# A change to a kernel

A Trainium2 kernel in Tile. Each change is traced through the code before it is run; then its result is given, and at the end why.

## The inputs

From the reference program:

~~~python
D_MODEL = 1024
BATCH = 1
SEQ = 1024
DEPTH = 2
N_MIXERS = 2
N_MLSTM_LAYERS = (DEPTH + 1) // 2
N_CONV_LAYERS = DEPTH // 2
MLSTM_INNER = 2 * D_MODEL
MLSTM_HEADS = 4
MLSTM_HEAD_DIM = MLSTM_INNER // MLSTM_HEADS
QKV_BLOCK = 4
MLSTM_CONV = 4
CHUNK = 64
CONF_KERNEL = 31
D_FF = 2816
FFN_CONV = 3
EPS = 1e-6
kernel_name = "hybrid_mlstm_conformer_convffn_adaln"
_first_inputs = setup_inputs
_narrow_inputs = setup_inputs
~~~

The reference program's inputs, by name, type and shape:

~~~text
x: float32 [1, 1024, 1024]
c: float32 [1, 1024]
ada_w: float32 [2, 1024, 6144]
ada_b: float32 [2, 6144]
norm_mix_g: float32 [2, 1024]
norm_ffn_g: float32 [2, 1024]
final_g: float32 [1024]
mlstm_w_up: float32 [1, 1024, 4096]
mlstm_conv_w: float32 [1, 4, 2048]
mlstm_conv_b: float32 [1, 2048]
mlstm_wq: float32 [1, 512, 4, 4]
mlstm_wk: float32 [1, 512, 4, 4]
mlstm_wv: float32 [1, 512, 4, 4]
mlstm_w_if: float32 [1, 6144, 8]
mlstm_b_if: float32 [1, 8]
mlstm_ln_w: float32 [1, 2048]
mlstm_skip: float32 [1, 2048]
mlstm_w_down: float32 [1, 2048, 1024]
conf_w_pw1: float32 [1, 1024, 2048]
conf_b_pw1: float32 [1, 2048]
conf_dw_w: float32 [1, 31, 1024]
conf_dw_b: float32 [1, 1024]
conf_ln_g: float32 [1, 1024]
conf_ln_b: float32 [1, 1024]
conf_w_pw2: float32 [1, 1024, 1024]
conf_b_pw2: float32 [1, 1024]
ffn_w_up: float32 [2, 1024, 5632]
ffn_conv_w: float32 [2, 3, 5632]
ffn_conv_b: float32 [2, 5632]
ffn_w_down: float32 [2, 2816, 1024]
~~~

## The kernel

This version passes the check below. Parts that the changes do not touch are left out, as marked.

~~~python
from contextlib import ExitStack
from itertools import chain
import concourse.bass as bass
import concourse.tile as tile
from concourse import mybir
from concourse._compat import with_exitstack
F32 = mybir.dt.float32
F32R = mybir.dt.float32r
AF = mybir.ActivationFunctionType
ALU = mybir.AluOpType
PSUM = bass.MemoryType.PSUM
DRAM = bass.MemoryType.DRAM
P = 128
D = 1024
S = 1024
DEPTH = 2
KB = D // P
HS = 512
NHALF = S // HS
INNER = 2048
IB = INNER // P
HEADS = 4
CB = IB // HEADS
DH = INNER // HEADS
NJ = S // P
FF = 2816
FB = FF // P
MK = 4
CK = 31
FK = 3
# ... lines 31 to 66 left out
PE_HALF = (6, 7)
PARTS = 6
# ... lines 69 to 72 left out
def trunk(ctx, tc, a):
    nc = tc.nc
    v, sc, gp, pe = nc.vector, nc.scalar, nc.gpsimd, nc.tensor
    dma = nc.sync.dma_start
    main = ctx.enter_context(tc.tile_pool(name="main", bufs=1))
    hpool = ctx.enter_context(tc.tile_pool(name="hpool", bufs=16))
    wpool = ctx.enter_context(tc.tile_pool(name="wpool", bufs=3))
    tpool = ctx.enter_context(tc.tile_pool(name="tpool", bufs=4))
    psum = ctx.enter_context(tc.tile_pool(name="psum", bufs=8, space=PSUM))
    dpool = ctx.enter_context(tc.tile_pool(name="dpool", bufs=1, space=DRAM))
    def phase(name, bufs=1, side=None):
        return tc.tile_pool(name=name, bufs=bufs, side=side, reuse_waits="tile")
    uid = [0]
    def nm(s):
        uid[0] += 1
        return f"{s}_{uid[0]}"
    def ps(shape=(P, HS)):
        return psum.tile(list(shape), F32, tag="ps", name=nm("ps"), padded_shape=[P, HS])
    def t512(dt=F32, tag="t512"):
        return tpool.tile([P, HS], dt, tag=tag, name=nm(tag))
    par = main.tile([P, NPAR], F32, name="par")
    dma(par, a["par"])
    def pv(name, *idx):
        o, w = PAR[name]
        i = 0
        dims = {
            "ada_b": (DEPTH, 48),
            "gmix": (DEPTH, KB),
            "gffn": (DEPTH, KB),
            "mcw": (MK, IB),
            "fcw": (DEPTH, FK, 2 * FB),
            "fcb": (DEPTH, 2 * FB),
            "dww": (CK, KB),
        }.get(name, (w,))
        for n, k in zip(dims, idx):
            i = i * n + k
        left = 1
        for n in dims[len(idx):]:
            left *= n
            i *= n
        return par[:, o + i : o + i + left]
# ... lines 114 to 127 left out
    ada_ = []
    def raw_tile(pool=wpool, bufs=3):
        return pool.tile([P, 1024], F32, tag="raw", name=nm("raw"), bufs=bufs)
    def ada_block(layer, b):
        crep, pool, bufs = ada_
        w = pool.tile([P, D], F32, tag="ada", name=nm("ada"), bufs=bufs)
        dma(w, a["ada"][layer, b])
        v.scalar_tensor_tensor(w, w, 1.0, crep, ALU.mult, ALU.mult, accum_out=mod[:, layer, b : b + 1])
        v.tensor_tensor(mod[:, layer, b : b + 1], mod[:, layer, b : b + 1], pv("ada_b", layer, b), ALU.add)
    def scale_of(layer, which, k0, k1):
        g = pv("gmix" if which == 0 else "gffn", layer)
        b = 24 * which + 8
        v.scalar_tensor_tensor(
            sclA[:, layer, which, k0:k1], mod[:, layer, b + k0 : b + k1], 1.0, g[:, k0:k1], ALU.add, ALU.mult
        )
    def ada_part(layer, part):
        for k in range(KB):
            ada_block(layer, 8 * part + k)
        if part in (1, 4):
            scale_of(layer, part // 3, 0, KB)
# ... lines 148 to 161 stand in the diff
    PASS = ((0, 0), (0, 1), (1, 0))
    def proj_k(o, w, acts, k, nk):
        tiles, n = w
        t, c = tiles[k // n], k % n * P
        for n, (i, j) in enumerate(PASS):
            pe.matmul(
                o,
# ... lines 169 to 180 left out
        sc.activation(r, total, AF.Sqrt, scale=1.0 / D, bias=epst)
        v.reciprocal(r, r)
        return r
    def operand(pool):
        return pool.tile([P, 2, HS], F32R, tag="h", name=nm("h"))
    def htile():
# ... lines 187 to 189 left out
    class Norm:
        PARTS = HALVES
        def __init__(self, x, layer, which):
            self.x, self.layer, self.which = x, layer, which
            self.acts = [[], []]
            self.r = [None] * len(self.PARTS)
            self.squared = [0] * len(self.PARTS)
        def affine(self, k):
            layer, which = self.layer, self.which
            b = 24 * which + k
            return sclA[:, layer, which, k : k + 1], mod[:, layer, b : b + 1]
        def square(self, h, k):
            c0, c1 = self.PARTS[h]
# ... lines 203 to 211 left out
        def stats(self, h):
            if self.r[h] is None:
                for k in range(self.squared[h], KB):
                    self.square(h, k)
                c0, c1 = self.PARTS[h]
# ... lines 217 to 229 left out
    class FfnNorm(Norm):
        def __init__(self, layer):
            super().__init__(x_[0], layer, 1)
            self.spill = dpool.tile([P, KB, S], F32, name=nm("x_d"))
# ... lines 234 to 280 left out
    class FinalNorm(Norm):
        PARTS = LAST
        def __init__(self):
            super().__init__(x_[0], 0, 0)
        def square(self, h, k):
            super().square(h, k)
            c0, c1 = self.PARTS[h]
            xs = self.x[:, k, c0:c1]
            sc.activation(xs, xs, AF.Identity, scale=pv("gfin")[:, k : k + 1])
        def apply(self, h, k):
            c0, c1 = self.PARTS[h]
# ... lines 292 to 296 left out
    def follow(make):
        def step(h, m):
            if (h, m) == (0, 0):
                norms.append(make())
            norm = norms[-1]
            if h == 0:
                return
            if m == 0:
                for k in range(norm.squared[h - 1], KB):
                    norm.square(h - 1, k)
            elif m == 1:
                norm.stats(h - 1)
            if m:
                for k in range(norm.squared[h], m + 1):
                    norm.square(h, k)
            if 1 <= m <= KB // 2:
                norm.apply(h - 1, 2 * m - 2)
                norm.apply(h - 1, 2 * m - 1)
        return step
    class Ready:
        def __init__(self, make, then):
            self.acts = [[], []]
            self.make, self.then = make, then
# ... lines 320 to 324 left out
    class Weights:
        def __init__(self, srcs):
            self.srcs = list(srcs)
            self.tiles = []
        def load(self, n, **kw):
            while len(self.tiles) < min(n, len(self.srcs)):
                self.tiles.append(load_weight(self.srcs[len(self.tiles)], **kw))
        def get(self, i):
            self.load(i + 2)
            return self.tiles[i]
    SKEW = 3
    def up_stream(ws, src, n, lead=3, both=False):
        ws.load(lead)
        first = [ws.tiles[i] for i in range(lead)]
# ... lines 339 to 377 left out
    def conv_tile(pool, nk):
        u = pool.tile([P, nk - 1 + S], F32, tag="u", name=nm("u"), bufs=3)
        gp.memset(u[:, : nk - 1], 0.0)
        return u
    def causal_conv(pool, u, o, h, taps, bias, nk, bufs):
        c0 = h * HS
        sc.copy(u[:, nk - 1 + c0 : nk - 1 + c0 + HS], o)
        c = pool.tile([P, HS], F32, tag="c", name=nm("c"), bufs=bufs)
        sc.activation(c, o, AF.Identity, scale=taps[nk - 1], bias=bias)
        for i in range(nk - 2, -1, -1):
            v.scalar_tensor_tensor(c, u[:, i + c0 : i + c0 + HS], taps[i], c, ALU.mult, ALU.add)
        return c
# ... lines 390 to 403 stand in the diff
                pe.matmul(
                    o,
                    w[:, i, k * P : (k + 1) * P],
# ... lines 407 to 456 stand in the diff
            self.p_d, self.hx = p_d, hx
            self.free, self.places, self.right = [], [{}], [None]
        def take(self):
            pool = self.free.pop(0)
            return operand(pool), pool
        def add(self, n=-1):
            self.places.append({name: [] for name in self.FORMS})
            self.right.append({name: [] for name in self.FORMS})
        def release(self, name):
            self.free += self.places[-2].pop(name)
            right = self.right[-1]
            while len(self.free) >= len(self.FORMS) and len(right["t4"]) < CHUNK // 2:
                self.forms(CHUNK * (len(self.right) - 2) + 2 * len(right["t4"]))
        def forms(self, j):
# ... lines 471 to 473 left out
            b11, b12, b21, b22 = (r[i][:, h * HS : (h + 1) * HS] for i in range(2) for h in range(2))
            def form(name, src):
                t, place = self.take()
                split(src, t[:, 0], t[:, 1])
                self.right[-1][name].append(t)
                self.places[-1][name].append(place)
# ... lines 480 to 492 left out
    HALF = KB // 2
    CHUNK = 8
    REST = FB - 2 * CHUNK
    def ffn(layer, normed, following, side, other):
        p_d = [dpool.tile([P, S], F32, name=nm("p_d")) for _ in range(FB)]
        with ExitStack() as es_h:
            hx = es_h.enter_context(phase(nm("hx"), 3 * HALF, side=side))
            ops = Operands(p_d, hx)
            with ExitStack() as es_u:
                ux = es_u.enter_context(phase(nm("ux"), side=side))
                down = ffn_up(layer, normed, p_d, hx, ux, es_u, other, ops)
            open_x(other)
            for k in range(KB):
# ... lines 506 to 544 stand in the diff
        at = lambda k, h: x[:, k, h * HS : (h + 1) * HS]
        for name in ("t1", "t3", "b22", "t2", "t4"):
            right[name] = []
        def form(name, src, take):
            t = take()
            split(src, t[:, 0], t[:, 1])
            right[name].append(t)
        def sub(out, p, q):
            v.tensor_tensor(out, p, q, ALU.subtract)
        def group(n):
            for k in range(HALF):
                if n == 0:
                    normed.plain(1, k)
                    sub(at(k, 0), at(k, 1), at(k, 0))
                    form("t1", at(k, 0), near)
                elif n == 1:
                    normed.plain(1, HALF + k)
                    sub(at(k, 1), at(HALF + k, 1), at(k, 1))
                    form("t3", at(k, 1), near)
                elif n == 2:
                    form("b22", at(HALF + k, 1), far)
                    sub(at(HALF + k, 1), at(HALF + k, 1), at(k, 0))
                    form("t2", at(HALF + k, 1), far)
                elif n == 3:
# ... lines 569 to 664 stand in the diff
    def ffn_down(layer, forms, p_d, ops, following, other):
        x = x_[0]
# ... lines 667 to 673 stand in the diff
                r = raw_tile()[:, :HS]
                dma(r, p_d[j][:, h * HS : (h + 1) * HS])
                t, _ = ops.take()
                split(r, t[:, 0], t[:, 1])
                acts[h].append(t)
            ws = Weights([a["fdownP"][layer, m] for m in range(KB)])
            place = lambda: ops.take()[0]
            lead = 3
            for c in range(2):
                right = ops.right[-1]
                if c == 0:
                    ops.add()
                s = Seven(forms, right, CHUNK // 2)
                s.banks[:4] = [ps() for _ in range(4)]
                for k in range(CHUNK // 2):
                    for q in range(4):
                        w, b = PRODUCTS[q]
                        t = getattr(s.forms, w)
                        for y, (i, z) in enumerate(PASS):
                            pe.matmul(
                                s.banks[q],
                                t[:, i, k * P : (k + 1) * P],
                                right[b][k][:, z, :],
                                start=k == 0 and y == 0,
                                stop=k == CHUNK // 2 - 1 and y == 2,
                            )
# ... lines 700 to 744 stand in the diff
                for i in range(lead):
                    proj_k(os[i], ws.tiles[i], acts[0], k, REST)
            for h, (c0, c1) in enumerate(LAST if layer == DEPTH - 1 else HALVES):
                for m in range(KB):
                    ws.load(m + 3, take=place)
                    w = ws.tiles[m]
                    at = c0 % HS
                    o = os[m] if not h and m < lead else proj(w, [t[:, :, at : at + c1 - c0] for t in acts[c0 // HS]])
                    residual(o, gate(m), m, c0)
                    following(h, m)
                    if not h and m >= 1 and len(acts[1]) < REST:
                        last(1)
    def mlstm(normed, x0, keep, k1, es1, es_x0):
        xc_d = [dpool.tile([P, S], F32, name=f"xc_d{j}") for j in range(IB)]
        sz_d = [dpool.tile([P, S], F32, name=f"sz_d{j}") for j in range(IB)]
        hn_d = [dpool.tile([P, S], F32, name=f"hn_d{j}") for j in range(IB)]
        v_d = [dpool.tile([NJ, P, DH], F32, name=f"v_d{h}") for h in range(HEADS)]
        rows_d = dpool.tile([2, HEADS, S], F32, name="rows_d")
        if True:
            m4 = keep.tile([P, 2, IB, 4], F32, name="m4")
            biases = keep.tile([P, HEADS, NJ, NJ], F32, name="biases")
            vmean = keep.tile([P, HEADS, NJ], F32, name="vmean")
            mask4 = cv("mask4")
            g2 = k1.tile([P, IB, 9], F32, name="g2")
            g1r = k1.tile([P, 2, IB, 8], F32R, name="g1r")
            gst = [k1.tile([P, P], F32R, name=f"gst{i}") for i in range(2)]
            for g in gst:
                gp.memset(g.bitcast(F32), 0.0)
            grow = k1.tile([16, S], F32, name="grow")
# ... lines 774 to 780 stand in the diff
            with phase("m0", 1) as mp:
                wxt = mp.tile([P, IB * 4 * 4 + 3 * IB * 8 * 4], F32, name="wxt")
                dma(wxt, a["wx"])
                wkx = wxt[:, : IB * 16].rearrange("p (j i o) -> p j i o", j=IB, i=4)
                wif = [
                    wxt[:, IB * 16 + n * IB * 32 : IB * 16 + (n + 1) * IB * 32].rearrange(
                        "p (j g o) -> p j g o", j=IB, g=8
# ... lines 788 to 790 left out
                wq = pv("wq").rearrange("p (j o) -> p j o", j=IB)
                wv = pv("wv").rearrange("p (j o) -> p j o", j=IB)
# ... lines 793 to 798 left out
                g1 = mp.tile([P, IB, 8], F32, name="g1", bufs=1)
# ... lines 800 to 816 left out
            with ExitStack() as es_z:
                es_u = ExitStack()
                mp = es_u.enter_context(phase("m1", 2))
# ... lines 820 to 865 left out
                right = {}
                def form(name, p, q, take, engine):
                    right[name] = []
                    for x, y in zip(right[p], right[q]):
                        t = take()
                        d, lo = t512(), t[:, 1]
                        v.tensor_tensor(d, x[:, 0].bitcast(F32), y[:, 0].bitcast(F32), ALU.subtract)
                        engine.tensor_tensor(lo, x[:, 1].bitcast(F32), y[:, 1].bitcast(F32), ALU.subtract)
                        v.tensor_tensor(d, d, lo.bitcast(F32), ALU.add)
                        split(d, t[:, 0], t[:, 1])
                        right[name].append(t)
# ... lines 877 to 882 left out
                for i, h, o in stream:
# ... lines 884 to 887 left out
                    taps = [pv("mcw", t, i) for t in range(MK)]
# ... lines 889 to 891 left out
                    xr = mp.tile([P, 2, HS], F32R, tag="xr", name=nm("xr"), bufs=4)
                    split(xc, xr[:, 0], xr[:, 1])
                    xrs[i].append(xr)
                    if h == NHALF - 1:
                        dma(xc_d[i], xcs[i])
                        adas(ADAX)
                        if i:
                            post(i - 1, us.pop(i - 1), xcs.pop(i - 1), xrs.pop(i - 1))
                        if i == T1_AT:
                            right.update(b11=B[0][:HALF], b21=B[0][HALF:], b12=B[1][:HALF], b22=B[1][HALF:])
                            zt = es_z.enter_context(phase("zt", HALF, side="right"))
# ... lines 903 to 954 stand in the diff
                tp = es_z.enter_context(phase("z3", 2 * HALF))
# ... lines 956 to 962 stand in the diff
                    for J in range(NJ):
                        pe.matmul(
                            og[:, J * 8 : (J + 1) * 8],
                            grow[:, J * P : (J + 1) * P],
                            cv("sel16")[:16],
                            start=True,
                            stop=True,
# ... lines 970 to 978 left out
                    R = HEADS * NJ
# ... lines 980 to 1031 left out
                    kt = gpool.tile([1, HEADS, NJ * NJ], F32, name="kt", bufs=1)
                    v.memset(kt, 0.0)
                    for d in range(1, NJ):
                        n = NJ - d
                        step = NJ + 1
                        dst = kt[:, :, d : d + step * (n - 1) + 1 : step]
                        src = kt[:, :, d - 1 : d - 1 + step * (n - 1) + 1 : step]
# ... lines 1039 to 1048 left out
                    at = gpool.tile([P, R], F32, name="gat", bufs=1)
                    oa = ps()
                    pe.transpose(oa[:, :R], A, ident[:R, :R])
                    v.tensor_copy(at, oa[:, :R])
                    v.tensor_tensor(
                        biases.rearrange("p h i j -> p (h i) j"),
                        ok[:, : HEADS * NJ * NJ].rearrange("p (r j) -> p r j", j=NJ),
                        at.rearrange("p (r u) -> p r u", u=1).broadcast_to([P, R, NJ]),
                        ALU.add,
                    )
                far = lambda: operand(tp)
# ... lines 1060 to 1097 stand in the diff
                scale_of(1, 0, 0, KB)
                scale_of(1, 1, 0, KB)
            es1.close()
            with phase("m2", 2) as mp, phase("m2w", 2) as wp:
                spilled = (hn_d, xc_d, sz_d)
                early = {}
                def tail(n):
                    early[n, 0] = gated(n, 0, spilled, htile())
                    early[n, 1] = gated(n, 1, spilled, htile())
                finish = attention(mp, wp, xc_d, v_d, hn_d, rows_d, m4, biases, vmean, tail)
# ... lines 1108 to 1114 stand in the diff
    def attention(mp, wp, xc_d, v_d, hn_d, rows_d, m4, biases, vmean, tail):
        mask4 = cv("mask4")
        nJ = HS // P
        heads, units = {}, {}
        def load_keys(hd):
            xr, ms = [], []
            for cc in range(CB):
                j = hd * CB + cc
                m = mp.tile([P, 2, P], F32R, tag="ms", name=nm("ms"), bufs=4)
                for i in range(2):
                    gp.tensor_tensor(
# ... lines 1126 to 1130 left out
                ms.append(m)
                r = raw_tile()
                dma(r, xc_d[j])
                ts = [htile() for _ in range(NHALF)]
                for h, t in enumerate(ts):
                    split(r[:, h * HS : (h + 1) * HS], t[:, 0], t[:, 1])
                xr.append(ts)
            heads[hd] = [xr, ms, None]
        def load_values(hd):
            vr = []
            for I2 in range(NJ // 2):
# ... lines 1142 to 1150 stand in the diff
                    vr.append(t)
            heads[hd][2] = vr
        def queries(hd, hf):
            xr, ms, _ = heads[hd]
            c0 = hf * HS
            mr = mp.tile([P, HS], F32, tag="mr", name=nm("mr"))
            dma(mr, rows_d[0, hd : hd + 1, c0 : c0 + HS].broadcast_to([P, HS]))
            grep = mp.tile([P, HS], F32, tag="grep", name=nm("grep"))
            dma(grep, rows_d[1, hd : hd + 1, c0 : c0 + HS].broadcast_to([P, HS]))
            mdg = wp.tile([P, nJ, P], F32, tag="mdg", name=nm("mdg"))
            gp.tensor_tensor(
# ... lines 1162 to 1178 left out
        def scores(hd, hf, I):
# ... lines 1180 to 1195 left out
            for J in range(vlo // P, nJ):
                Jg = nJ * hf + J
                src = un["mdg"][:, J, :] if Jg == I else un["mr"][:, J * P : (J + 1) * P]
# ... lines 1199 to 1213 left out
        def values(hd, hf, I):
            vr = heads[hd][2]
            un = units[hd, hf]
            _, tlo = span(hf, I)
# ... lines 1218 to 1229 left out
        def evacuate(hd, hf):
            un = units[hd, hf]
            sq = un["sq"] = t512()
            un["nsb"] = []
            for cc in range(CB):
                t = wp.tile([P, HS], F32, tag="nsb", name=nm("nsb"), bufs=4)
                sc.copy(t, un["num"][cc])
                un["nsb"].append(t)
                s = sq if cc == 0 else t512()
                sc.activation(s, t, AF.Square)
                if cc:
                    v.tensor_tensor(sq, sq, s, ALU.add)
# ... lines 1242 to 1264 left out
        done = None
        for n in range(len(items) + LAG):
# ... lines 1267 to 1278 left out
            if n >= LAG:
                hd, hf, I = items[n - LAG]
                values(hd, hf, I)
                if done:
                    finish(*done)
                    done = None
                if I == nJ * (hf + 1) - 1:
                    evacuate(hd, hf)
                    done = (hd, hf)
        return lambda: finish(*done)
    def gated(j, h, spilled, t):
        hn_d, xc_d, sz_d = spilled
# ... lines 1291 to 1297 left out
        sc.activation(xc, xc, AF.Identity, scale=pv("skip", j))
# ... lines 1299 to 1302 left out
    def mlstm_down(stream, spilled, following):
        L = 0
        x = x_[0]
        gate = lambda m: mod[:, L, 16 + m : 17 + m]
# ... lines 1307 to 1325 left out
    def conformer(normed, following):
        L = 1
        order = [b for j in range(KB - len(PE_HALF)) for b in (j, KB + j)]
        tail = [b for h in range(NHALF) for j in PE_HALF for b in (j, KB + j)]
        ws = Weights([a["pw1"][b] for b in order + tail] + [a["pw2"][m] for h in range(NHALF) for m in range(KB)])
# ... lines 1331 to 1402 left out
        with phase("conf", 2) as cp:
# ... lines 1404 to 1426 left out
            def conv_pe_group(j, u4, taps, g):
                G = 4 * j + g
# ... lines 1429 to 1466 left out
            def conv_pe_half(j, h):
# ... lines 1468 to 1470 left out
                for g in range(4):
                    G = 4 * j + g
# ... lines 1473 to 1587 left out
        lead = 3
# ... lines 1589 to 1591 left out
        squares, rest = square_sum(1), mean_and_scale(1)
# ... lines 1593 to 1655 left out
    parts = {
        "ada_b": col(f["ada_b"]),
        "gmix": col(f["norm_mix_g"]),
        "gffn": col(f["norm_ffn_g"]),
        "gfin": col(f["final_g"][None]),
        "mcw": col(f["mlstm_conv_w"][0]),
# ... lines 1662 to 1698 left out
    down = f["ffn_w_down"].reshape(DEPTH, FB, P, D)
# ... lines 1700 to 1734 left out
~~~

## The check

Each version is built for the chip and then run in the instruction-level simulator with its race detector on. The run must end, and the outputs must be finite and agree with the reference within bounds. A version can fail by a data race, a semaphore race, a deadlock, NaN or inf, wrong values, a read of memory that it has not written, or a refusal by the build. The simulator fills memory that was never written with NaN and refuses most reads of bytes that still belong to an earlier tile. Tile gives a tile its slot at its first write; tiles of one tag take their slots in the order in which the code first writes them, while other ready work may be reordered; a deadlock over slots is found when the kernel is built. The race detector takes semaphore waits and drains, with what follows from them, as order. Queue order serves between TensorE's matmuls and transposes, except in the row-tile case below; on another engine it does not order a compute instruction's write after an earlier compute instruction's read, whatever the distance. It also counts as data races, when nothing orders them, two engines on one PSUM bank and 32-partition quadrant, reads included; two matmuls from different row tiles of one tiling mode into one bank and quadrant; and two Pool instructions in which different Q7 cores both read or both write the same 16 partitions, the cores being counted from each operand's start partition. A wait on an engine's compute instruction covers its earlier compute instructions. Most reads of SBUF or PSUM bytes last written under another tensor's name are refused, padding included.

## Change 1, to the kernel above

~~~diff
--- before.py
+++ after.py
@@ -148,14 +148,21 @@
     def split(raw, out_hi, out_lo, engine=None):
         sc.copy(out_hi, raw)
         (engine or v).tensor_tensor(out_lo, raw, out_hi.bitcast(F32), ALU.subtract)
-    def load_weight(src, tag="wu", pool=wpool, bufs=6, ahead=30, engine=None, take=None):
+    def double(pool=wpool, tag="wu", bufs=3):
+        return pool.tile([P, 2, 2 * HS], F32R, tag=tag, name=nm(tag), bufs=bufs)
+    def load_weight(src, tag="wu", pool=wpool, bufs=3, ahead=30, engine=None, take=None):
         with tc.high_priority(ahead):
             r = raw_tile()
-            n = src.shape[-1] // 2
-            dma(r[:, : 2 * n], src)
+            n = src.shape[-1]
+            dma(r[:, :n], src)
+            if not take:
+                t = double(pool, tag, bufs)
+                split(r[:, :n], t[:, 0, :n], t[:, 1, :n], engine)
+                return [t], n // P
+            n //= 2
             w = []
             for i in range(2):
-                t = take() if take else pool.tile([P, 2, 512], F32R, tag=tag, name=nm(tag), bufs=bufs)
+                t = take()
                 split(r[:, i * n : i * n + n], t[:, 0, :n], t[:, 1, :n], engine)
                 w.append(t)
             return w, n // P
@@ -390,14 +397,6 @@
     def residual(o, gate, m, c0):
         xs = x_[0][:, m, c0 : c0 + o.shape[-1]]
         v.scalar_tensor_tensor(xs, o, gate, xs, ALU.mult, ALU.add)
-    def ring(*parts):
-        slots = [(pool, tag, n) for pool, tag, n in parts for _ in range(n)]
-        at = [0]
-        def take():
-            pool, tag, n = slots[at[0] % len(slots)]
-            at[0] += 1
-            return pool.tile([P, 2, HS], F32R, tag=tag, name=nm(tag), bufs=n)
-        return take
     def chain_products(o, w, acts, n, first, last):
         for k in range(n):
             for q, (i, j) in enumerate(PASS):
@@ -407,50 +406,102 @@
                     acts[k][:, j, :],
                     start=first and k == 0 and q == 0,
                     stop=last and k == n - 1 and q == 2,
+                    skip_group_check=True,
                 )
+    def single(pool, tag, bufs):
+        return lambda: pool.tile([P, 2, HS], F32R, tag=tag, name=nm(tag), bufs=bufs)
     class Forms:
-        def __init__(self, g, val, take, engine=None):
-            self.src, self.take, self.engine = (g, val), take, engine
+        LATE = ("s1", "raw1", "raw0")
+        def __init__(self, g, val, one, engine=None):
+            self.src, self.one, self.engine = (g, val), one, engine
             self.raw = [None, None]
-            self.rest = None
+            self.s1_ = None
         def load(self, i):
             if self.raw[i] is None:
                 self.raw[i] = raw_tile()
                 dma(self.raw[i], self.src[i])
             return self.raw[i][:, :HS], self.raw[i][:, HS:]
+        def two(self, i, left, right):
+            self.load(i)
+            t = double()
+            split(self.raw[i], t[:, 0], t[:, 1], self.engine)
+            setattr(self, left, t[:, :, :HS])
+            setattr(self, right, t[:, :, HS:])
         def form(self, name, src):
-            t = self.take()
+            t = self.one()
             split(src, t[:, 0], t[:, 1], self.engine)
             setattr(self, name, t)
         def early(self, keep=True):
-            a11, a12 = self.load(0)
-            self.form("a11", a11)
-            self.form("a12", a12)
+            self.two(0, "a11", "a12")
             if not keep:
                 self.raw[0] = None
         def sums(self):
+            if self.s1_ is not None:
+                return
             a11, a12 = self.load(0)
             a21, a22 = self.load(1)
-            s1 = t512()
-            gp.tensor_tensor(s1, a21, a22, ALU.add)
-            gp.tensor_tensor(a21, a11, a21, ALU.subtract)
-            gp.tensor_tensor(a11, s1, a11, ALU.subtract)
-            gp.tensor_tensor(a12, a12, a11, ALU.subtract)
-            self.rest = [("s1", s1), ("s3", a21), ("s2", a11), ("s4", a12), ("a22", a22)]
-        def late(self, n=5, i=0):
-            if self.rest is None:
-                self.sums()
-            for _ in range(n):
-                self.form(*self.rest.pop(i))
+            self.s1_ = s1 = t512()
+            v.tensor_tensor(s1, a21, a22, ALU.add)
+            v.tensor_tensor(a21, a11, a21, ALU.subtract)
+            v.tensor_tensor(a11, s1, a11, ALU.subtract)
+            v.tensor_tensor(a12, a12, a11, ALU.subtract)
+        def late(self, *what):
+            self.sums()
+            for w in what or self.LATE:
+                if w == "s1":
+                    self.form("s1", self.s1_)
+                elif w == "raw1":
+                    self.two(1, "s3", "a22")
+                elif w == "raw0":
+                    self.two(0, "s2", "s4")
+                else:
+                    half = {"s2": 0, "s4": 1}[w]
+                    self.form(w, self.raw[0][:, half * HS : (half + 1) * HS])
     PRODUCTS = (("a11", "b11"), ("a12", "b21"), ("s1", "t1"), ("s3", "t3"), ("s2", "t2"), ("s4", "b22"), ("a22", "t4"))
+    ORDER = (0, 3, 2, 1, 6, 4, 5)
+    ONTO = {1: 0, 5: 2, 6: 3}
     class Seven:
         def __init__(self, forms, right, n):
             self.forms, self.right, self.n = forms, right, n
             self.banks = [None] * 7
+            self.done = set()
         def product(self, q):
             w, b = PRODUCTS[q]
-            o = self.banks[q] = ps()
-            chain_products(o, getattr(self.forms, w), self.right[b], self.n, True, True)
+            if q in ONTO:
+                self.banks[q] = self.banks[ONTO[q]]
+            else:
+                self.banks[q] = ps()
+            chain_products(self.banks[q], getattr(self.forms, w), self.right[b], self.n, q not in ONTO, True)
+        def combine(self, q, top, bottom, ready):
+            o, done = self.banks, self.done
+            done.add(q)
+            halves = lambda t: (t[:, :HS], t[:, HS:])
+            if q == 0:
+                sc.copy(halves(top())[1], o[0])
+            elif q == 1:
+                ready("c11", o[1])
+            elif q == 2:
+                sc.copy(halves(bottom())[1], o[2])
+            if q in (2, 3) and {2, 3} <= done:
+                c22 = halves(bottom())[1]
+                v.tensor_tensor(c22, c22, o[3], ALU.add)
+            if q == 4:
+                c12, (c21, c22) = halves(top())[1], halves(bottom())
+                self.at = c12 if 6 in done else c21
+                v.tensor_tensor(self.at, c12, o[4], ALU.add)
+                v.tensor_tensor(c22, c22, self.at, ALU.add)
+                ready("c22", c22)
+                if 6 in done:
+                    v.tensor_tensor(c21, c12, o[6], ALU.add)
+                    ready("c21", c21)
+            if (q in (4, 5)) and {4, 5} <= done:
+                c12 = halves(top())[1]
+                v.tensor_tensor(c12, self.at, o[5], ALU.add)
+                ready("c12", c12)
+            if q == 6 and 4 in done:
+                c21 = halves(bottom())[0]
+                v.tensor_tensor(c21, c21, o[6], ALU.add)
+                ready("c21", c21)
     class Operands:
         FORMS = ("b11", "b21", "t1", "t3", "b22", "t2", "t4")
         def __init__(self, p_d, hx):
@@ -506,39 +557,55 @@
                 dma(x_[0][:, k, :], normed.spill[:, k, :])
             ffn_down(layer, down, p_d, ops, following, other)
     def ffn_up(layer, normed, p_d, hx, ux, es_u, other, ops):
-        first = ring((wpool, "wu", 6))
         pairs = {}
-        def pair(j, take):
-            pairs[j] = Forms(a["fup"][layer, j], a["fup"][layer, FB + j], take)
+        def pair(j, one):
+            pairs[j] = Forms(a["fup"][layer, j], a["fup"][layer, FB + j], one)
             pairs[j].early(j >= LEAD)
-            if 0 < j < 3:
-                pairs[j].engine = gp
         LEAD = 3
         for j in range(LEAD):
-            pair(j, first)
+            pair(j, lambda: operand(hx))
         right = {"b11": normed.acts[0][:HALF], "b21": normed.acts[0][HALF:]}
         seven = [Seven(pairs[j], right, HALF) for j in range(LEAD)]
         u = {}
         def channel(b, pool=ux):
             u[b] = pool.tile([P, FK - 1 + S], F32, tag="u", name=nm("u"), bufs=2 + (pool is ux))
             gp.memset(u[b][:, : FK - 1], 0.0)
-        def part(b, h):
-            return u[b][:, FK - 1 + h * HS : FK - 1 + (h + 1) * HS]
-        def keep(j, s):
-            channel(j)
-            sc.copy(part(j, 1), s.banks[0])
-        def join(j, s):
-            v.tensor_tensor(part(j, 0), part(j, 1), s.banks[1], ALU.add)
+        def body(b):
+            return u[b][:, FK - 1 :]
+        def evacuate(j, s, q):
+            def top():
+                if j not in u:
+                    channel(j)
+                return body(j)
+            def bottom():
+                if FB + j not in u:
+                    channel(FB + j, rx if j % 2 == 0 else ux)
+                return body(FB + j)
+            def ready(name, at):
+                if name == "c11":
+                    sc.copy(top()[:, :HS], at)
+                s.ready.add(name)
+                if name in ("c11", "c12") and {"c11", "c12"} <= s.ready:
+                    s.gate = conv(j)
+                    sc.activation(s.gate, s.gate, AF.Silu)
+                elif name in ("c21", "c22") and {"c21", "c22"} <= s.ready:
+                    s.val = conv(FB + j)
+                if len(s.ready) == 4:
+                    v.tensor_tensor(s.gate, s.gate, s.val, ALU.mult)
+                    dma(p_d[j], s.gate)
+                    del u[j], u[FB + j]
+            s.combine(q, top, bottom, ready)
+        for s in seven:
+            s.ready = set()
         for j, s in enumerate(seven):
             s.product(0)
-            keep(j, s)
+            evacuate(j, s, 0)
             if j == 1:
-                pairs[0].late(2)
+                pairs[0].late("s1")
                 normed.stats(1)
-            elif j == 2:
-                pairs[0].late(1, 2)
-        for s in seven:
+        for j, s in enumerate(seven):
             s.product(1)
+            evacuate(j, s, 1)
         near = lambda: htile()
         far = lambda: operand(hx)
         x = normed.x
@@ -569,96 +636,72 @@
                     sub(at(HALF + k, 0), at(HALF + k, 0), at(HALF + k, 1))
                     form("t4", at(HALF + k, 0), far)
         group(0)
-        pairs[0].late(2)
-        pairs[1].late(1)
+        pairs[0].late("raw1")
+        pairs[1].late("s1")
         group(1)
-        for j, s in enumerate(seven):
-            join(j, s)
         both = seven[:2]
         for q in range(2, 4):
             group(q)
-            if q == 3:
-                pairs[1].late(1)
+            if q == 2:
+                pairs[0].late("raw0")
+                pairs[1].late("raw1")
             for s in both:
                 s.product(q)
         close_x()
         rx = es_u.enter_context(phase(nm("rx"), side=other))
         ops.extra, ops.bufs = rx, 2
-        more = ring((rx, "wx", 2), (wpool, "wu", 6))
-        def conv(b, h):
+        more = single(rx, "w1", 2)
+        def conv(b):
             taps = [pv("fcw", layer, t, b) for t in range(FK)]
-            c = rx.tile([P, HS], F32, tag="c", name=nm("c"), bufs=5)
-            sc.activation(c, part(b, h), AF.Identity, scale=taps[FK - 1], bias=pv("fcb", layer, b))
-            c0 = h * HS
+            c = rx.tile([P, S], F32, tag="c", name=nm("c"), bufs=2)
+            sc.activation(c, body(b), AF.Identity, scale=taps[FK - 1], bias=pv("fcb", layer, b))
             for i in range(FK - 2, -1, -1):
-                v.scalar_tensor_tensor(c, u[b][:, i + c0 : i + c0 + HS], taps[i], c, ALU.mult, ALU.add)
+                v.scalar_tensor_tensor(c, u[b][:, i : i + S], taps[i], c, ALU.mult, ALU.add)
             return c
-        def tail(j, s, q):
-            if q in (0, 1, 3):
-                return
-            g, val = j, FB + j
-            o = s.banks
-            g0, g1 = part(g, 0), part(g, 1)
-            if q == 2:
-                s.gates = [conv(g, 0)]
-                channel(val, rx if j % 2 == 0 else ux)
-                sc.copy(part(val, 1), o[2])
-                return
-            v0, v1 = part(val, 0), part(val, 1)
-            if q == 4:
-                v.tensor_tensor(g1, g1, o[4], ALU.add)
-                v.tensor_tensor(v0, g1, o[3], ALU.add)
-                v.tensor_tensor(g1, g1, v1, ALU.add)
-                v.tensor_tensor(v1, v1, v0, ALU.add)
-            elif q == 5:
-                v.tensor_tensor(g1, g1, o[5], ALU.add)
-                s.gates.append(conv(g, 1))
-            elif q == 6:
-                v.tensor_tensor(v0, v0, o[6], ALU.add)
-                for h in range(NHALF):
-                    c = conv(val, h)
-                    sc.activation(s.gates[h], s.gates[h], AF.Silu)
-                    gp.tensor_tensor(c, s.gates[h], c, ALU.mult)
-                    dma(p_d[j][:, h * HS : (h + 1) * HS], c)
-                del u[g], u[val]
-        for q in range(4, 7):
-            pairs[1].late(1)
-            if q == 6:
-                pairs[2].take = more
-                pairs[2].late()
-            for j, s in enumerate(both):
+        for j, s in enumerate(both):
+            for q in (2, 3):
+                evacuate(j, s, q)
+        pairs[1].one = pairs[2].one = more
+        pairs[1].late("s2", "s4")
+        for j, s in enumerate(both):
+            for q in range(4, 7):
                 s.product(q)
-                if q == 4:
-                    tail(j, s, 2)
-                tail(j, s, q)
+                evacuate(j, s, q)
+                if (j, q) == (1, 5):
+                    pairs[2].late("s1", "raw1")
+        pairs[2].late("raw0")
         for name in ops.FORMS:
             ops.places[0][name] = [hx if name in ("b22", "t2", "t4") else hpool] * HALF
         ops.add()
+        down = None
         for j in range(2, FB):
             s = seven[j] if j < LEAD else Seven(pairs.pop(j), right, HALF)
-            first = 2 if j < LEAD else 0
-            for q in range(first, 7):
+            if j >= LEAD:
+                s.ready = set()
+            for n, q in enumerate(ORDER):
+                if q in s.done:
+                    continue
                 s.product(q)
-                if q == max(first, 1) and j + 1 < FB:
-                    pair(j + 1, more)
-                    pairs[j + 1].load(1)
-                if q == 0:
-                    keep(j, s)
-                elif q == 1:
-                    join(j, s)
-                if j == FB - 1:
+                if n == 0 and s.forms.s1_ is not None and not hasattr(s.forms, "s2"):
+                    s.forms.late("raw0")
+                evacuate(j, s, q)
+                if j + 1 < FB:
+                    if q == (2 if j < LEAD else 1):
+                        pair(j + 1, more)
+                        pairs[j + 1].load(1)
+                    elif q == 6:
+                        pairs[j + 1].late("s1", "raw1")
+                else:
                     ops.release(PRODUCTS[q][1])
-                tail(j, s, q)
-                if q == 4 and j + 1 < FB:
-                    pairs[j + 1].late()
-                if j == FB - 1:
-                    if q == 2:
-                        down = down_forms(layer, 0, 0, ring((wpool, "wu", 6)), gp)
-                    elif q == 4:
-                        down.late()
+                    if q == 1:
+                        down = down_forms(layer, 0, 0, single(wpool, "raw", 3))
+                    elif q == 6:
+                        down.late("s1", "raw1")
+                    elif q == 5:
+                        down.late("raw0")
         return down
-    def down_forms(layer, c, m, take, engine=None):
-        f = Forms(a["fdownS"][layer, c, m], a["fdownS"][layer, c, m + 1], take, engine)
+    def down_forms(layer, c, m, one):
+        f = Forms(a["fdownS"][layer, c, m], a["fdownS"][layer, c, m + 1], one)
         f.early()
         f.load(1)
         return f
@@ -667,7 +710,7 @@
         gate = lambda m: mod[:, layer, 40 + m : 41 + m]
         with phase(nm("dx"), side=other) as dx:
             ops.extra, ops.bufs = dx, 1
-            take = ring((dx, "wx", 2), (wpool, "wu", 6))
+            one = single(dx, "w1", 2)
             acts = [[], []]
             def last(h):
                 j = FB - REST + len(acts[h])
@@ -700,45 +743,52 @@
                 for m in range(0, KB, 2):
                     if m:
                         s = Seven(forms, right, CHUNK // 2)
-                    kt = []
-                    for q in range(7):
-                        if m or q > 3:
+                    o = s.banks
+                    for n, q in enumerate(ORDER if m else (0, 1, 2, 3, 6, 4, 5)):
+                        if m or q not in (0, 1, 2, 3):
                             s.product(q)
+                        if not n and m:
+                            forms.late("raw0")
                         if m == KB - 2:
                             if c == 0:
                                 ops.release(PRODUCTS[q][1])
                             else:
                                 ops.free += ops.places[-1].pop(PRODUCTS[q][1])
                         if (m + 2, c) != (KB, 1):
-                            if q == 4:
-                                forms = down_forms(layer, c + (m + 2) // KB, (m + 2) % KB, take)
-                            elif q == 5:
-                                forms.late()
+                            if q == 1:
+                                forms = down_forms(layer, c + (m + 2) // KB, (m + 2) % KB, one)
+                            elif q == 6:
+                                forms.late("s1", "raw1")
+                            elif q == 5 and m == KB - 2:
+                                forms.late("raw0")
+                        elif q in (1, 6, 5):
+                            ws.load(1 + (1, 6, 5).index(q))
+                            if q == 5:
+                                ops.free.sort(key=lambda pool: pool is hpool)
+                                for _ in range(REST):
+                                    last(0)
+                        s.done.add(q)
+                        if q == 0:
+                            k1 = t512()
+                            sc.copy(k1, o[0])
+                            if not m:
+                                residual(o[0], gate(m), m, 0)
+                        elif q == 1:
+                            residual(o[1], gate(m), m, 0)
+                        elif q == 2:
+                            k5 = t512()
+                            sc.copy(k5, o[2])
                         elif q == 4:
-                            ws.load(lead)
-                        elif q == 5:
-                            ops.free.sort(key=lambda pool: pool is hpool)
-                            for _ in range(REST):
-                                last(0)
-                        o = s.banks
-                        if q in (0, 2):
-                            kt.append(t512())
-                            sc.copy(kt[-1], o[q])
-                        if q in (0, 1):
-                            residual(o[q], gate(m), m, 0)
-                        elif q == 4:
-                            k1, k5 = kt
                             v.tensor_tensor(k1, k1, o[4], ALU.add)
-                            residual(k1, gate(m), m, HS)
-                            residual(k5, gate(m), m, HS)
-                            v.tensor_tensor(k1, k1, o[3], ALU.add)
-                            residual(k1, gate(m + 1), m + 1, 0)
                             v.tensor_tensor(k5, k5, k1, ALU.add)
                             residual(k5, gate(m + 1), m + 1, HS)
+                            residual(k1, gate(m), m, HS)
+                            residual(k1, gate(m + 1), m + 1, 0)
+                            residual(o[6], gate(m + 1), m + 1, 0)
                         elif q == 5:
                             residual(o[5], gate(m), m, HS)
-                        elif q == 6:
-                            residual(o[6], gate(m + 1), m + 1, 0)
+                        if q in (2, 3) and {2, 3} <= s.done:
+                            v.tensor_tensor(k5, k5, o[3], ALU.add)
             ops.free.sort(key=lambda pool: pool is hpool)
             os = [ps() for _ in range(lead)]
             for k in range(REST):
@@ -774,7 +824,7 @@
             gtok = k1.tile([P, NJ, 8], F32, name="gtok")
             lead = 3
             ws = Weights([a["mup"][j] for j in range(IB)])
-            ws.load(1, tag="wux", pool=ada_[1], bufs=2, ahead=0, engine=gp)
+            ws.load(1, tag="wux", pool=ada_[1], bufs=1, ahead=0, engine=gp)
             ws.load(lead, ahead=0, engine=gp)
             stream = up_stream(ws, normed, IB, lead, True)
             stream = chain([next(stream)], stream)
@@ -903,52 +953,37 @@
                             form("t1", "b12", "b11", lambda: operand(zt), T1_ENG)
                         if i == IB - 1:
                             break
-                take = ring((wpool, "wu", 6))
                 pairs, outs = {}, {}
                 def pair(j):
-                    pairs[j] = Forms(a["mup"][IB + j], a["mup"][IB + KB + j], take, gp if j >= 2 else None)
-                    pairs[j].early(j != 1)
-                def out(j, s, q):
-                    o = s.banks[q]
-                    if q == 0:
-                        outs[j] = [zp.tile([P, S], F32, tag="zg", name=nm("zg"))]
-                    elif q == 2:
-                        outs[j].append(zp.tile([P, S], F32, tag="zv", name=nm("zv")))
-                    parts = [t[:, h * HS : (h + 1) * HS] for t in outs[j] for h in range(NHALF)]
-                    c11, c12 = parts[:2]
-                    if q > 1:
-                        c21, c22 = parts[2:]
-                    if q == 0:
-                        sc.copy(c12, o)
-                    elif q == 1:
-                        v.tensor_tensor(c11, c12, o, ALU.add)
-                        sc.activation(c11, c11, AF.Silu)
-                    elif q == 2:
-                        sc.copy(c22, o)
-                    elif q == 4:
-                        v.tensor_tensor(c12, c12, o, ALU.add)
-                        v.tensor_tensor(c21, c12, s.banks[3], ALU.add)
-                        v.tensor_tensor(c12, c12, c22, ALU.add)
-                        v.tensor_tensor(c22, c22, c21, ALU.add)
-                        sc.activation(c22, c22, AF.Silu)
-                    elif q == 5:
-                        v.tensor_tensor(c12, c12, o, ALU.add)
-                        sc.activation(c12, c12, AF.Silu)
-                        dma(sz_d[j], outs[j][0])
-                    elif q == 6:
-                        v.tensor_tensor(c21, c21, o, ALU.add)
-                        sc.activation(c21, c21, AF.Silu)
-                        dma(sz_d[KB + j], outs[j][1])
-                def step(j, q):
-                    seven[j].product(q)
-                    out(j, seven[j], q)
+                    pairs[j] = Forms(a["mup"][IB + j], a["mup"][IB + KB + j], z1, gp if j >= 2 else None)
+                    pairs[j].early()
+                def step(j, q, multiply=True):
+                    s = seven[j]
+                    if multiply:
+                        s.product(q)
+                    def tile(n, tag):
+                        def get():
+                            if (j, n) not in outs:
+                                outs[j, n] = zp.tile([P, S], F32, tag=tag, name=nm(tag))
+                            return outs[j, n]
+                        return get
+                    top, bottom = tile(0, "zg"), tile(1, "zv")
+                    def ready(name, at):
+                        n, h = int(name[1]) - 1, int(name[2]) - 1
+                        t = (top, bottom)[n]()
+                        sc.activation(t[:, h * HS : (h + 1) * HS], at, AF.Silu)
+                        s.ready.add(name)
+                        if {f"c{n + 1}1", f"c{n + 1}2"} <= s.ready:
+                            dma(sz_d[n * KB + j], t)
+                    s.combine(q, top, bottom, ready)
                 both = range(2)
+                z1 = single(wpool, "raw", 3)
                 for j in both:
                     pair(j)
-                pairs[0].late(1)
-                pairs[0].late(1, 2)
+                pairs[0].late("raw0")
                 seven = {j: Seven(pairs[j], right, HALF) for j in both}
                 for j in both:
+                    seven[j].ready = set()
                     seven[j].product(0)
                 post(IB - 1, us.pop(IB - 1), xcs.pop(IB - 1), xrs.pop(IB - 1))
                 es_u.close()
@@ -956,7 +991,7 @@
                 gpool = es_z.enter_context(phase("m1g", 1))
                 zp = es_z.enter_context(phase("z", 2, side="right"))
                 for j in both:
-                    out(j, seven[j], 0)
+                    step(j, 0, False)
                 def gates():
                     v.tensor_scalar(vmean, vmean, -1.0 / DH, None, ALU.mult)
                     og = ps()
@@ -1060,38 +1095,40 @@
                 for j in both:
                     step(j, 1)
                 form("t3", "b22", "b12", far, v)
-                pairs[0].late(3)
-                pairs[1].late(1)
+                pairs[0].late("s1", "raw1")
+                step(0, 2)
+                step(0, 5)
+                pairs[1].late("s1", "raw1")
                 gate_steps = gates()
-                for q in range(2, 7):
-                    if q == 2:
-                        form("t2", "b22", "t1", far, gp)
-                    elif q == 3:
-                        form("t4", "b21", "t2", htile, gp)
-                    for j in both:
-                        if (j, q) != (0, 5):
-                            seven[j].product(q)
-                        if (j, q) == (0, 2):
-                            seven[0].product(5)
-                        out(j, seven[j], q)
-                    if q < 6:
-                        pairs[1].late(1)
-                    if q == 4:
+                form("t2", "b22", "t1", far, gp)
+                for j, q in ((1, 2), (0, 3), (1, 3)):
+                    step(j, q)
+                form("t4", "b21", "t2", htile, gp)
+                step(0, 4)
+                pairs[1].late("raw0")
+                for q in (6, 4, 5):
+                    if q == 6:
+                        step(0, 6)
+                    step(1, q)
+                    if q == 6:
                         pair(2)
                         pairs[2].load(1)
-                    elif q == 6:
-                        pairs[2].late()
+                    elif q == 4:
+                        pairs[2].late("s1", "raw1")
                 for j in range(2, KB):
                     s = seven[j] = Seven(pairs[j], right, HALF)
+                    s.ready = set()
                     if j < KB - 1:
                         adas(ADAZ)
-                    for q in range(7):
+                    for n, q in enumerate(ORDER):
                         step(j, q)
+                        if n == 0:
+                            pairs[j].late("raw0")
                         if q == 1 and j + 1 < KB:
                             pair(j + 1)
                             pairs[j + 1].load(1)
-                        elif q == 4 and j + 1 < KB:
-                            pairs[j + 1].late()
+                        elif q == 6 and j + 1 < KB:
+                            pairs[j + 1].late("s1", "raw1")
                         if q == 2:
                             next(gate_steps, None)
                 scale_of(0, 1, 0, KB)
@@ -1108,7 +1145,7 @@
                 def ready(h, k):
                     return early[k, h] if (k, h) in early else gated(k, h, spilled, htile())
                 ws = Weights(a["mdown"][m] for m in range(KB))
-                ws.load(1, tag="vr", pool=mp)
+                ws.load(1, tag="vr", pool=mp, bufs=3)
                 stream = up_stream(ws, Ready(ready, finish), KB, 3)
                 stream = chain([next(stream)], stream)
         return stream, spilled
@@ -1142,9 +1179,9 @@
                 r = raw_tile()
                 r3 = r.rearrange("p (i c) -> p i c", i=2)
                 dma(r3, v_d[hd][2 * I2 : 2 * I2 + 2].rearrange("i s c -> s i c"))
-                pool, tag = ((wpool, "wu"), (mp, "vr"))[I2 % 2]
+                both = double(*((wpool, "wu"), (mp, "vr"))[I2 % 2])
                 for i in range(2):
-                    t = pool.tile([P, 2, DH], F32R, tag=tag, name=nm("vr"), bufs=6)
+                    t = both[:, :, i * DH : (i + 1) * DH]
                     b = vmean[:, hd, 2 * I2 + i : 2 * I2 + i + 1]
                     sc.activation(t[:, 0], r3[:, i], AF.Identity, bias=b)
                     v.scalar_tensor_tensor(t[:, 1], r3[:, i], b, t[:, 0].bitcast(F32), ALU.add, ALU.subtract)
~~~

### Trace

1. Hunks in order.
 - `double` and `load_weight`: tag `wu` goes from six 4 KiB tiles to three 8 KiB ones.
 - `ring` is removed and `single` added. `chain_products` gains `skip_group_check`.
 - `Forms` gets `two`, `s1_` and `late(*what)`.
 - `Seven` gets `ONTO`, `ORDER`, `done` and `combine`.
 - `ffn_up`: full-width `conv`, tag `c` with 2 buffers, tag `w1`, s1 forms in `hx`.
 - `ffn_down`: shared banks and a new order.
 - mLSTM z part: `step`, with s1 in tag `raw`.
 - `wux` at 1 buffer, `vr` at 3, `load_values` in doubles.

2. `ONTO` arithmetic. Write p0..p6 for the products. Bank 0 holds p0 then p0+p1, bank 2 holds p2 then p2+p5, bank 3 holds p3 then p3+p6. Targets are c11=p0+p1, c12=p0+p4+p2+p5, c21=p0+p4+p3+p6 and c22=p0+p4+p2+p3.
 - Order 0,3,2,1,6,4,5: q=0 copies p0 to c12. q=2 makes c22=p2 and then adds o[3]=p3. At q=4, with 6 done, `at` is c12=p0+p4, c22 is completed, and c21=c12+(p3+p6). At q=5, c12=at+(p2+p5). All four match.
 - Order 4,5,6 (`both` in `ffn_up`): `at` is c21=p0+p4, c12=c21+o[5] at q=5, and c21 gains p3+p6 only at q=6. It matches.
 - z part, j=0, order 0,1,2,5,3,4,6: q=5 does nothing yet. q=4 writes c21, completes c22, then c12=c21+bank 2. q=6 completes c21.

3. Does an intermediate value survive until it is read? Bank 0 is read by `sc.copy(halves(top())[1], o[0])` before `product(1)` in every printed order. Bank 3 is added at the later of 2 and 3, and product 6 always comes after both. Bank 2 is copied at q=2, before product 5. The tile's tracked dependencies make the later matmul wait for those reads. The Trainium skill's PSUM page says a matmul without `first_mm` adds where the bit is set and that a synchronised read mid-group is allowed. p0, p2 and p3 start with `start=True` over the same 512 columns, so the bits are set and each bank has one tile only.

4. `ffn_down`, m=0: the printed loop writes `s.banks[:4]`, four separate banks, so p1 is not on bank 0. Hence `if not m: residual(o[0], ...)` adds p0 and q=1 adds p1. For m≥2 only o[1]=p0+p1 is added. k5=p2+p3 before product 6, then k5+=k1 gives c22. c21 gets k1 plus o[6]=p3+p6, and c12 gets k1 plus o[5]=p2+p5. The sums agree.

5. Is `late("raw0")` always done before s2 or s4 is used? In `ffn_down` it runs at n=0 for m≥2, at q=5 with m=KB-2 for the next c, and at q=5 of j=21 for the first. In `ffn_up`, j=2 skips n=0 because 0 is in `done`, but `pairs[2].late("raw0")` already ran. From j=3 it runs at n=0. `sums` returns early once `s1_` is set, so raw tiles are not transformed twice.

6. Slots of `wu` in `ffn_up` (3).
 - Pairs 0..2 take all three. They are freed by the three `product(1)` calls, before `late("raw1")` takes number 4.
 - Number 5 is pair 0's s2/s4 and number 6 is pair 1's s3/a22. Pair 1's s2/s4 go to two `w1` slots.
 - Number 7 (pair 2, at (1,5)) and number 8 follow the frees by (0,5) and (0,6).
 - Steady trip j=3: a11/a12 is freed at q=1, where `pair(4)` takes one. a22 is freed at q=6, where `raw1` takes one. s2/s4 is freed at q=5 of j, before raw0 of j+1. No cycle.

7. Slots of `raw` (3) in the z part, where s1 now shares the tag.
 - Pair 0 raw0, pair 1 raw0 and pair 0 raw1 fill three. `late("raw0")` frees the first, and s1 of pair 0 takes it.
 - raw1 of pair 0 is then freed, and pair 1 raw1 takes that. s1 of pair 1 waits for `step(0, 2)`, emitted just before.
 - j=3: two raws and one s1 make exactly three. raw0 is split after product 0, s1 ends at q=2, and pair 4 loads at q=1, the next in `ORDER`. It fits.

8. Last FFN trip, j=21: `down` keeps raw0 until q=5 and s1 in `raw` until product 2 of `ffn_down`. `ops.release` at q=4 and 5 builds forms whose loads (partly left out) may need two `raw` slots. Would that block? One slot is free, and the other returns when raw0 is split. That split needs only a `wu` slot, freed by product 5 of j=21, and no new raw tile. So two slots serve the forms while s1 waits, and t1 can be built.

9. `hx` has 12 slots. Two s1 tiles, then b22 and t2 (8), make 10. t4 needs four, two of them from the s1 tiles, which end at product 2, emitted before `group(3)`. Product 2 needs only t1, so it closes.

10. `ux` tag `u` has 3 slots: gates 0, 1, 2, and val 1 is a fourth. It waits for u[0], whose last use is `conv(0)` at (0,5). That needs product 4 in a new bank and product 5 on bank 2. Held banks are 2 and 3 of both j, four of eight, so j=0 completes without val 1. Tag `c` needs a gate and a val at a time: 2 slots, freed after `dma(p_d[j], s.gate)`.

11. `rx` is opened before the first `bottom` call. `evacuate(j,s,1)` earlier reaches only `top`, and c12 is not ready, so `conv` is not called. `conv` reads `u[b][:, i : i + S]`, i≤1, inside 1026 columns. The first 2 are memset and both halves are written before `ready` allows it.

12. `load_weight` with 768 columns (`fdownP`, REST=6) gives one tile and n=6, so `tiles[k // n]` is tile 0 for k<6. The `take` path keeps 3+3. Three such loads follow q=1, 6, 5, each after a `wu` release. `load_values` uses two doubles per tag per head, out of three.

13. Space: `wu` 24 KiB as before, `vr` 24, `wux` unchanged. `rx` tag `c` falls from 10 to 8 KiB while `w1` equals the old `wx`. Operands are SBUF or one PSUM input per Vector add, and Pool receives no PSUM operand.

14. No fault stands. Uses of `wu` or `ring` in the conformer lines are left out. The riskiest new access is product 1, 5 or 6 accumulating onto a bank already read, closed by `start=first and k == 0 and q == 0` with first false and by the copy or add emitted before it. The forecast is a pass, with slot deadlock as the leftover risk.

Verdict before the run: it passes the check (chance of passing: 77 in 100).

### Result

The version passed the check. It also gave the right result on a Trainium2 chip.

## Why change 1 passed

A near version deadlocked:

~~~text
DeadlockException: Deadlock detected!
Tile u_1331_8470 (needed by I-8471, InstMemset from kernel.py::572) is waiting for a slot of tag 'u' of pool 'rx_1282' (bufs=2); all of that tag's slots are held by u_1283_8057, u_1301_8219.
Tile c_1296_8165 (needed by I-8166, InstActivation from kernel.py::657) is waiting for a slot of tag 'c' of pool 'rx_1282' (bufs=2); all of that tag's slots are held by c_1289_8114, c_1290_8132.
Tile u_1316_8338 (needed by I-8339, InstMemset from kernel.py::572) is waiting for a slot of tag 'u' of pool 'ux_1232' (bufs=3); all of that tag's slots are held by u_1250_7846, u_1284_8061, u_1313_8309.
[cut]
~~~

From that version to this one:

~~~diff
--- before.py
+++ after.py
@@ -664,10 +664,10 @@
         pairs[1].one = pairs[2].one = more
         pairs[1].late("s2", "s4")
-        for q in range(4, 7):
-            if q == 6:
-                pairs[2].late("s1", "raw1")
-            for j, s in enumerate(both):
+        for j, s in enumerate(both):
+            for q in range(4, 7):
                 s.product(q)
                 evacuate(j, s, q)
+                if (j, q) == (1, 5):
+                    pairs[2].late("s1", "raw1")
         pairs[2].late("raw0")
         for name in ops.FORMS:
~~~

The tightest place is tag `c` of `rx`, which has `bufs=2`. `conv` takes one slot for the gate once c11 and c12 are ready, and one for the value once c21 and c22 are ready. The gate stays held until `v.tensor_tensor(s.gate, s.gate, s.val, ALU.mult)` and `dma(p_d[j], s.gate)`.

`for j, s in enumerate(both):` outside `for q in range(4, 7):` keeps this right. For j=0, product 5 completes c12 (gate), product 6 completes c21 (value), and the multiply and the DMA that free the two slots come in code order before j=1 writes its gate.

The near version had q outside. At q=5 both j write gates, filling both slots; at q=6 the value of j=0 needs a third. Only that value's multiply could free a gate, so the slots are never freed. The message fits: `c_1296_8165` waits while `c_1289_8114` and `c_1290_8132` hold the tag; the consecutive names make them likely the gates of j=0 and j=1. The two `u` waits are likely consequences, since padded inputs stay held until their `conv` runs.

The rule comes from the message and from tiles of one tag being first written in code order. Moving `late("s1", "raw1")` to `(j, q) == (1, 5)` keeps it ahead of the last product 6.

The trace in hindsight. Step 10 decided it: "Tag `c` needs a gate and a val at a time: 2 slots, freed after `dma(p_d[j], s.gate)`". That holds only because j is the outer loop, which the step used without quoting it or testing the other nesting. Step 14 named the shared PSUM banks as riskiest; the near message shows the `c` tag was the narrow place.



Step 8 rested on left-out loads in `forms`; steps 7 and 12 also passed over left-out users of their tags. The pass settles the slot doubts for the build, and the right result on the chip settles the sums and the accumulation onto banks already read.

To carry over. When a tag's buffers are cut to what one item needs, and none of an item's slots is freed before it has taken its last, run the loop nest by hand in code order and check that no second item takes its first slot before the first item has taken its last.
